# A change to a kernel

A Trainium2 kernel in raw Bass. Each change is traced through the code before it is run; then its result is given, and at the end why.

## The inputs

From the reference program:

~~~python
D_MODEL = 1024
BATCH = 1
SEQ = 512
DEPTH = 1
CHUNK = 64
HEAD_DIM = 64
N_HEADS_SB = 8
N_HEADS_CA = 8
D_SB = N_HEADS_SB * HEAD_DIM
D_CA = N_HEADS_CA * HEAD_DIM
D_MIX = D_SB + D_CA
QUERY_BLOCK = 128
LEFT_CHUNKS = 8
BAND = (LEFT_CHUNKS + 1) * CHUNK
REL_CLIP = 128
N_GROUPS = 4
EXPERTS_PER_GROUP = 8
TOP_K = 2
D_EXPERT = 256
LN_EPS = 1e-5
DEEPNORM_ALPHA = (2.0 * DEPTH) ** 0.25
DEEPNORM_BETA = (8.0 * DEPTH) ** -0.25
kernel_name = "hybrid_stickbreak_chunkrel_hmoe_deepnorm"
_drawn_inputs = setup_inputs
def setup_inputs(seed: int = 0) -> dict:
    key = jax.random.key(seed)
    ks = jax.random.split(key, 16)
    f32 = jnp.float32
    d = D_MODEL
    x = jax.random.normal(ks[0], (BATCH, SEQ, d), f32)
    w_in = jax.random.normal(ks[1], (DEPTH, d, 3 * D_SB + 3 * D_CA), f32) * d ** -0.5
    col_scale = jnp.concatenate([
        jnp.ones((2 * D_SB,), f32), jnp.full((D_SB,), DEEPNORM_BETA, f32),
        jnp.ones((2 * D_CA,), f32), jnp.full((D_CA,), DEEPNORM_BETA, f32)])
    w_in = w_in * col_scale
    w_out = jax.random.normal(ks[2], (DEPTH, D_MIX, d), f32) * D_MIX ** -0.5 * DEEPNORM_BETA
    rel_bias = jax.random.normal(ks[3], (DEPTH, N_HEADS_CA, 2 * REL_CLIP + 1), f32) * 0.1
    ln1_g = 1.0 + 0.01 * jax.random.normal(ks[4], (DEPTH, d), f32)
    ln1_b = 0.01 * jax.random.normal(ks[5], (DEPTH, d), f32)
    w_group = jax.random.normal(ks[6], (DEPTH, d, N_GROUPS), f32) * d ** -0.5
    b_group = 0.01 * jax.random.normal(ks[7], (DEPTH, N_GROUPS), f32)
    w_expert = jax.random.normal(ks[8], (DEPTH, N_GROUPS, d, EXPERTS_PER_GROUP), f32) * d ** -0.5
    b_expert = 0.01 * jax.random.normal(ks[9], (DEPTH, N_GROUPS, EXPERTS_PER_GROUP), f32)
    eshape = (DEPTH, N_GROUPS, EXPERTS_PER_GROUP)
    w_gate = jax.random.normal(ks[10], eshape + (d, D_EXPERT), f32) * d ** -0.5
    w_up = jax.random.normal(ks[11], eshape + (d, D_EXPERT), f32) * d ** -0.5 * DEEPNORM_BETA
    w_down = jax.random.normal(ks[12], eshape + (D_EXPERT, d), f32) * D_EXPERT ** -0.5 * DEEPNORM_BETA
    ln2_g = 1.0 + 0.01 * jax.random.normal(ks[13], (DEPTH, d), f32)
    ln2_b = 0.01 * jax.random.normal(ks[14], (DEPTH, d), f32)
    return {"x": x, "w_in": w_in, "w_out": w_out, "rel_bias": rel_bias,
            "ln1_g": ln1_g, "ln1_b": ln1_b, "w_group": w_group, "b_group": b_group,
            "w_expert": w_expert, "b_expert": b_expert, "w_gate": w_gate, "w_up": w_up,
            "w_down": w_down, "ln2_g": ln2_g, "ln2_b": ln2_b}
def setup_inputs(seed=0):
    import zlib
    import numpy as np
    out = dict(_drawn_inputs(seed))
    spreads = {}
    factors = {'rel_bias': 8.0,
     'ln1_g': 4.53,
     'ln1_b': 4.153,
     'b_group': 8.0,
     'b_expert': 8.0,
     'ln2_g': 5.481,
     'ln2_b': 5.744}
    for name, (base, spread) in spreads.items():
        noise = np.random.default_rng([zlib.crc32(name.encode()), seed]).standard_normal(out[name].shape)
        drawn = base * np.exp(spread * noise) if base else spread * noise
        out[name] = __import__('jax').numpy.asarray(drawn.astype(out[name].dtype))
    for name, factor in factors.items():
        out[name] = (out[name] * factor).astype(out[name].dtype)
    return out
~~~

## The kernel

This version passes the check below. Parts that the changes do not touch are left out, as marked.

~~~python
from contextlib import ExitStack
import concourse.bass as bass
from concourse import mybir
F32 = mybir.dt.float32
F32R = mybir.dt.float32r
BF16 = mybir.dt.bfloat16
I32 = mybir.dt.int32
ALU = mybir.AluOpType
ACT = mybir.ActivationFunctionType
AX = mybir.AxisListType
P = 128
NEG = -1e30
# ... lines 13 to 15 left out
ds = bass.ds
def build(nc, x, w_in, w_out, rel_bias, ln1_g, ln1_b, w_group, b_group, w_expert, b_expert,
          w_gate, w_up, w_down, ln2_g, ln2_b, out):
    DEPTH, D, _ = w_in.shape
    S = x.shape[1]
    T = S // P
    KD = D // P
    DH = 64
    D_SB = D // 2
    PAIRS_SB = D_SB // P
    PAIRS = D // P
# ... lines 27 to 29 left out
    G = w_group.shape[2]
    EG = w_expert.shape[3]
    E = G * EG
    F = w_gate.shape[4]
    FB = F // P
    ALPHA = (2.0 * DEPTH) ** 0.25
    SCALE = DH ** -0.5
    SLOTS = 64
    RING = 6
    EXPERT_ROUNDS = E // RING
    assert DEPTH == 1 and T == 4 and KD == 8 and E == 32 and FB == 2 and PAIRS_SB == 4
    CHUNKS_V = KD
    FIRST_QK = CHUNKS_V
    FIRST_OUT = FIRST_QK + 2 * PAIRS
    CHUNKS = FIRST_OUT + KD
    UNITS = T
    W = [(b + 1) * P for b in range(T)]
# ... lines 47 to 50 left out
    with ExitStack() as ctx:
        base = (nc.sbuf_base + 63) // 64 * 64
        top = [base]
        def at(name, shape, dt, offset):
            return nc.alloc_sbuf_tensor_at(name, shape, dt, offset=offset)
# ... lines 56 to 60 left out
        def sb(name, shape, dt=F32):
            t = at(name, shape, dt, top[0])
            top[0] += size(shape, dt)
            return t
# ... lines 65 to 72 stand in the diff
        eps = sb("eps", [P, 1])
        row_sum = sb("row_sum", [P, 2 * T])
        nmean = sb("nmean", [P, 2 * T])
# ... lines 76 to 78 left out
        y_rows_off = top[0]
        y_rows = sb("y_rows", [P, 2, D])
        squares = at("squares", [P, 2, D], F32, y_rows_off)
        xeT = sb("xeT", [P, 2, KD, SLOTS])
        silu_g = sb("silu_g", [P, 2, FB, SLOTS])
        hid = sb("hid", [P, 2, FB, SLOTS])
        idx_all = sb("idx_all", [SLOTS, 2, E], I32)
# ... lines 86 to 91 left out
        before = sb("before", [P, P], BF16)
# ... lines 93 to 128 left out
        arena = (top[0] + 63) // 64 * 64
        top[0] = arena
# ... lines 131 to 134 left out
        Z = sb("Z", [P, 2, 2, S])
# ... lines 136 to 142 left out
        raw = sb("raw", [P, 2, D])
        w_hi = sb("w_hi", [P, 2, D], F32R)
        w_lo = sb("w_lo", [P, 2, D], F32R)
        mask_off = top[0]
        yT_hi = sb("yT_hi", [P, KD, S], F32R)
        yT_lo = sb("yT_lo", [P, KD, S], F32R)
        arena_end = top[0]
        causal_off = top[0]
        causal = sb("causal", [P, S])
        at_rank = at("at_rank", [P, 2 * T, SLOTS], F32, causal_off)
        line = at("line", [HEADS_CA, LINE], F32, mask_off)
# ... lines 154 to 168 stand in the diff
        bank = ctx.enter_context(nc.psum_tensor("bank", [P, 8, 512], F32))
        SC = bank[:, 0:2, :]
        TR = [bank[:, 2, :], bank[:, 3, :]]
        PQ, PK = bank[:, 4, :], bank[:, 5, :]
        PV = bank[:, 6, 0:P]
# ... lines 174 to 180 stand in the diff
        s_mask = sem("s_mask")
        s_rb = sem("s_rb"); s_line = sem("s_line"); s_line_out = sem("s_line_out"); s_bias = sem("s_bias")
        s_bmask = sem("s_bmask")
# ... lines 184 to 187 left out
        s_pq = sem("s_pq"); s_pk = sem("s_pk"); s_q = sem("s_q"); s_k = sem("s_k")
# ... lines 189 to 197 left out
        s_pv = [sem("s_pv0"), sem("s_pv1")]
        s_y = sem("s_y"); s_yt = sem("s_yt"); s_yTh = sem("s_yTh"); s_yTl = sem("s_yTl")
        s_mix = sem("s_mix")
        s_vec = sem("s_vec"); s_vec2 = sem("s_vec2")
        s_res = sem("s_res"); s_mean = sem("s_mean"); s_centred = sem("s_centred"); s_sq = sem("s_sq")
        s_sqrt = sem("s_sqrt"); s_rstd = sem("s_rstd"); s_gain = sem("s_gain"); s_h = sem("s_h")
# ... lines 204 to 207 left out
        s_slots = sem("s_slots"); s_empty = sem("s_empty"); s_lower = sem("s_lower"); s_slotted = sem("s_slotted"); s_idx = sem("s_idx")
        s_xe0 = sem("s_xe0")
        s_w = [sem(f"s_w{r}") for r in range(RING)]
# ... lines 211 to 217 stand in the diff
        s_scaled = sem("s_scaled")
        s_res1 = sem("s_res1"); s_out = sem("s_out")
# ... lines 220 to 224 left out
        w_gate_v = w_gate.rearrange("l g e (p c) f -> p (l g e) (c f)", p=P)
        w_up_v = w_up.rearrange("l g e (p c) f -> p (l g e) (c f)", p=P)
        w_down_v = w_down.rearrange("l g e (b p) d -> p (l g e) b d", p=P)
        y_v = y_dram.rearrange("(k t p) d -> p k t d", k=2, p=P)
        def everywhere(row, n):
# ... lines 230 to 235 stand in the diff
        block = ctx.enter_context(nc.Block())
        @block.sync
        def _(sp):
            for t in range(T):
                sp.dma_start(hx[:, t, :], x_v[:, t, :]).then_inc(s_x[t], 16)
            def chunk_free(n):
                if not isinstance(n, int) or n >= 2:
                    sp.wait_ge(s_hi, n - 1)
                    sp.wait_ge(s_lo, n - 1)
            for n in range(CHUNKS_V):
                chunk_free(n)
                src = bass.AP(w_in_v.tensor, w_in_v[:, n, 2 * D_SB:2 * D_SB + 1].offset,
                              [[3 * D, P], [3 * D_SB, 2], [1, D_SB]])
# ... lines 249 to 258 left out
            for first_col, first_pair, pairs in ((0, 0, PAIRS_SB), (3 * D_SB, PAIRS_SB, PAIRS - PAIRS_SB)):
                with sp.Fori(0, pairs) as i:
                    for j in range(2):
                        chunk_free(FIRST_QK + 2 * first_pair + j + 2 * i)
                        sp.nop(nofuse=True)
                        src = w_in_v[:, :, ds(first_col + j * D_SB + P * i, P)]
                        sp.dma_start(raw[:, j, :].rearrange("p (c m) -> p c m", c=KD), src).then_inc(s_raw[j], 16)
                if first_pair == 0:
                    sp.dma_start(gain[:, :], everywhere(ln1_g[0], D)).then_inc(s_vec, 16)
                    sp.dma_start(shift[:, :], everywhere(ln1_b[0], D)).then_inc(s_vec, 16)
                    sp.dma_start(b_route[:, 0:G], everywhere(b_group[0], G)).then_inc(s_rw, 16)
                    sp.dma_start(b_route[:, G:], everywhere(b_expert[0], E)).then_inc(s_rw, 16)
                    with nc.allow_non_contiguous_dma(reason="router weights, once, short rows"):
                        sp.dma_start(w_route[:, :, 0:G], w_group[0].rearrange("(p c) g -> p c g", p=P)
                                     ).then_inc(s_rw, 16)
# ... lines 274 to 295 stand in the diff
                sp.wait_ge(s_h, t + 1)
# ... lines 297 to 304 stand in the diff
                    sp.nop(nofuse=True)
                    expert_weights(r, rd * RING + r)
# ... lines 307 to 312 stand in the diff
                with sp.Fori(1, n_passes) as ps:
                    with sp.Fori(0, E) as e:
                        sp.wait_ge(s_dn, E * ps + e)
                        sp.nop(nofuse=True)
                        expert_weights(0, e)
# ... lines 318 to 323 left out
            for t in range(T):
                sp.wait_ge(s_h, T + t + 1)
                sp.dma_start(out_v[:, t, :], hx[:, t, :]).then_inc(s_out, 16)
            sp.wait_ge(s_out, 16 * T)
        @block.gpsimd
        def _(pool):
# ... lines 330 to 338 left out
            pool.iota(iota_i[:, :], pattern=[[1, SLOTS]], base=0, channel_multiplier=0).then_inc(s_const, 1)
# ... lines 340 to 345 left out
            def low_part(n, slot):
                pool.wait_ge(s_hi, n + 1)
                nc.gpsimd.tensor_tensor(w_lo[:, slot, :], raw[:, slot, :], w_hi[:, slot, :].bitcast(F32),
                                        ALU.subtract).then_inc(s_lo, 1)
# ... lines 350 to 359 left out
            with pool.Fori(0, PAIRS_SB) as i:
# ... lines 361 to 363 left out
                low_part(FIRST_QK + 4 + 2 * i, 0)
                relu(i, 3)
# ... lines 366 to 375 stand in the diff
            pool.wait_ge(s_logit, T)
            pool.memset(xe[:, :, :], 0.0).then_inc(s_xe0, 1)
# ... lines 378 to 380 left out
            def get(q, n, e):
                nc.gpsimd.tensor_copy(idx_get[:, q:q + 1], idx_all[:, 0, ds(e, 1)]).then_inc(s_gidx, 1)
# ... lines 383 to 386 left out
                    in_offset=bass.IndirectOffsetOnAxis(ap=idx_get[:, q:q + 1], axis=0), bounds_check=S - 1,
                    oob_is_err=False).then_inc(s_get[q], 16)
# ... lines 389 to 395 stand in the diff
                    out=y_dram, out_offset=bass.IndirectOffsetOnAxis(ap=idx_put[:, q:q + 1], axis=0),
                    in_=y_rows[0:SLOTS, q, :], in_offset=None, bounds_check=2 * S - 1,
                    oob_is_err=False).then_inc(s_put[q], 16)
            get(0, 0, 0)
            get(1, 1, 1)
            def step(q, n, use, last=False):
                if not last:
                    pool.wait_ge(s_xeT, n + 1)
                    pool.nop(nofuse=True)
                    get(q, n + 2, n + 2)
                if not isinstance(n, int) or n >= 2:
                    pool.wait_ge(s_put[q], 16 * use)
                    pool.nop(nofuse=True)
                put(q, n, n)
# ... lines 410 to 416 left out
            for q in range(2):
                pool.wait_ge(s_put[q], 16 * (E // 2))
            pool.wait_ge(s_passes, 1)
            n_passes = pool.value_load(passes_i[0:1, 0:1], min_val=0, max_val=S // SLOTS)
            with pool.If(n_passes > 1):
                with pool.Fori(1, n_passes) as ps:
                    pool.wait_ge(s_idx, ps + 1)
                    pool.nop(nofuse=True)
                    with pool.Fori(0, E) as e:
                        n = E * ps + e
                        get(0, n, e)
                        put(0, n, e)
                        pool.wait_ge(s_put[0], 16 * n + (16 - 8 * E))
                        pool.nop(nofuse=True)
            with pool.Else():
                pool.nop(nofuse=True)
# ... lines 433 to 439 stand in the diff
            act.sem_inc(s_wlog, CREDIT_WLOG)
            act.sem_inc(s_scan, CREDIT_SCAN)
            for h in range(2):
                act.sem_inc(s_tr[h], CREDIT_TR)
                act.sem_inc(s_wT[h], CREDIT_WT)
                act.sem_inc(s_pv[h], CREDIT_PV)
            act.sem_inc(s_y, CREDIT_Y)
# ... lines 447 to 449 left out
            def high_part(n, slot, use, used=None):
                act.wait_ge(s_raw[slot], 16 * use + 16)
# ... lines 452 to 454 left out
                nc.scalar.activation(w_hi[:, slot, :], raw[:, slot, :], ACT.Copy).then_inc(s_hi, 1)
            def turned_x(c):
                act.wait_ge(s_xT, c + 1)
                nc.scalar.activation(xT_hi[:, c, :], bank[:, c, :], ACT.Copy).then_inc(s_xTh, 1)
# ... lines 459 to 469 left out
            for b in (4, 0, 2, 6):
                nc.scalar.activation(values[:, b % 4, (b // 4) * D_SB:(b // 4 + 1) * D_SB], bank[:, b, :],
                                     ACT.Copy).then_inc(s_vout_a, 1)
                if b == 4:
                    high_part(FIRST_QK + 1, 1, FIRST_QK // 2, (s_vused, CHUNKS_V))
            def k_high(i):
                act.wait_ge(s_pk, i + 1)
# ... lines 477 to 486 left out
            def weights_out(i, o, h=0):
                b, u = ORDER[o], unit(i, o)
                act.wait_ge(s_tr[h], u + 1 + CREDIT_TR)
                act.wait_ge(s_pv[h], u + CREDIT_PV)
                nc.scalar.activation(wT[:, h, 0:W[b]], TR[h][:, 0:W[b]], ACT.Copy).then_inc(s_wT[h], 1)
# ... lines 492 to 522 left out
            def soft_weights(i, o):
                b, u = ORDER[o], unit(i, o)
                act.wait_ge(s_nmx, u - UNITS * PAIRS_SB + 1)
# ... lines 526 to 569 left out
            for t in range(T):
                act.wait_ge(s_hT, t + 1)
                nc.scalar.activation(hT[:, 0:KD // 2, t * P:(t + 1) * P],
                                     bank[:, 2 * t, :].rearrange("p (c s) -> p c s", c=KD // 2), ACT.Copy
# ... lines 574 to 576 left out
            act.wait_ge(s_eexp, 1)
            nc.scalar.activation(eexp[:, :], edif[:, :], ACT.Exp).then_inc(s_eexp, 1)
            act.wait_ge(s_hst, 16 * T)
# ... lines 580 to 604 stand in the diff
        @block.vector
        def _(dve):
            dve.wait_ge(s_rb, 16)
# ... lines 608 to 611 left out
            for c in range(KD):
                dve.wait_ge(s_xTh, c + 1)
                nc.vector.tensor_tensor(xT_lo[:, c, :], bank[:, c, :], xT_hi[:, c, :].bitcast(F32),
                                        ALU.subtract).then_inc(s_xTl, 1)
# ... lines 616 to 620 left out
            nc.vector.tensor_scalar(iota_big[:, :], iota_f[:, 0:EG], BIG, None, ALU.add).then_inc(s_bmask, 1)
# ... lines 622 to 650 left out
            def weights_out(i, o, h=1):
                b, u = ORDER[o], unit(i, o)
                dve.wait_ge(s_tr[h], u + 1 + CREDIT_TR)
                dve.wait_ge(s_pv[h], u + CREDIT_PV)
# ... lines 655 to 657 left out
            def masked(i, o):
# ... lines 659 to 661 left out
                nc.vector.tensor_tensor(Z[:, b % 2, :, 0:W[b]], SC[:, :, 0:W[b]],
                                        causal[:, S - W[b]:].unsqueeze(1).broadcast_to([P, 2, W[b]]),
                                        ALU.add).then_inc(s_z, 1)
            def later_sum(i, o):
# ... lines 666 to 674 left out
                nc.vector.tensor_tensor(z, z, L[:, b % 2, :, 0:W[b]], ALU.subtract).then_inc(s_wlog, 1)
            def y_free(i):
                dve.wait_ge(s_yt, i + 1)
            def y_out(i, o):
                b, u = ORDER[o], unit(i, o)
                dve.wait_ge(s_pv[1], u + 1 + CREDIT_PV)
                if o == 0:
                    y_free(i)
                nc.vector.tensor_copy(y_pair[:, b, :], PV).then_inc(s_y, 1)
            def pair_out(i):
                dve.wait_ge(s_yt, i + 2)
                nc.vector.tensor_scalar(yT_hi[:, ds(i, 1), :].rearrange("p c s -> p (c s)"), YT, 1.0, None,
                                        ALU.mult).then_inc(s_yTh, 1)
                dve.wait_ge(s_yTh, i + 1)
                nc.vector.tensor_tensor(yT_lo[:, ds(i, 1), :].rearrange("p c s -> p (c s)"), YT,
                                        yT_hi[:, ds(i, 1), :].rearrange("p c s -> p (c s)").bitcast(F32),
                                        ALU.subtract).then_inc(s_yTl, 1)
# ... lines 692 to 714 left out
            def biased(i, o):
# ... lines 716 to 719 left out
                nc.vector.tensor_tensor(Z[:, b % 2, :, 0:W[b]], SC[:, :, 0:W[b]], heads, ALU.add).then_inc(s_z, 1)
# ... lines 721 to 729 left out
            def soft_y_out(i, o):
                b, u = ORDER[o], unit(i, o)
                dve.wait_ge(s_pv[1], u + 1 + CREDIT_PV)
# ... lines 733 to 735 left out
                nc.vector.tensor_tensor(y_pair[:, b, :].rearrange("p (h d) -> p h d", h=2),
                                        PV.rearrange("p (h d) -> p h d", h=2),
                                        pinv[:, o, :].unsqueeze(2).broadcast_to([P, 2, DH]),
                                        ALU.mult).then_inc(s_y, 1)
# ... lines 740 to 762 left out
            with dve.Fori(PAIRS_SB, PAIRS - 1) as i:
                softmax_pair(i, True)
            softmax_pair(PAIRS - 1, False)
            def mean(n):
# ... lines 767 to 779 stand in the diff
                nc.vector.scalar_tensor_tensor(out=hx[:, t, :], in0=hx[:, t, :], scalar=ALPHA,
                                               in1=bank[:, 2 * t:2 * t + 2, :].rearrange("p b n -> p (b n)"),
                                               op0=ALU.mult, op1=ALU.add, accum_out=row_sum[:, t:t + 1]
                                               ).then_inc(s_res, 1)
                mean(t)
                if t >= 2:
                    scaled(t - 2)
            scaled(T - 2)
            scaled(T - 1)
# ... lines 789 to 830 left out
            nc.vector.tensor_tensor(edif[:, :], emax[:, 1, :], emax[:, 0, :], ALU.subtract).then_inc(s_eexp, 1)
# ... lines 832 to 850 left out
            def fill_slots(ps):
# ... lines 852 to 855 left out
                dve.wait_ge(s_slotted, ps + 1)
# ... lines 857 to 859 left out
                dve.wait_ge(s_empty, ps + 1)
                nc.vector.scalar_tensor_tensor(out=idx_all[:, :, :], in0=found, scalar=-1.0, in1=empty[:, :, :],
                                               op0=ALU.add, op1=ALU.add).then_inc(s_idx, 1)
# ... lines 863 to 871 left out
            then(nc.vector.tensor_scalar(esum[:, :], eexp[:, :], 1.0, None, ALU.add))
            then(nc.vector.reciprocal(einv[:, :], esum[:, :]))
            then(nc.vector.tensor_tensor(gate[:, 0, :], einv[:, :], gprob[:, :], ALU.mult))
            then(nc.vector.tensor_tensor(gate[:, 1, :], eexp[:, :], gate[:, 0, :], ALU.mult))
            def step(q, n):
                dve.wait_ge(s_xeT, n + 1)
                wait_gu(n)
                nc.vector.tensor_copy(xeT[:, q, :, :], XE).then_inc(s_xeTs, 1)
            def wait_gu(n):
                if not isinstance(n, int) or n >= 2:
# ... lines 882 to 909 stand in the diff
                    dve.wait_ge(s_put[0], 16 * E * ps + (-8 * E))
                    nc.vector.tensor_scalar(rank[:, :, :], rank[:, :, :], float(-SLOTS), None, ALU.add
                                            ).then_inc(s_lower, 1)
                    dve.wait_ge(s_lower, ps)
                    fill_slots(ps)
# ... lines 915 to 922 stand in the diff
            dve.wait_ge(s_vec2, 32)
            for t in range(T):
                dve.wait_ge(s_first[t], 32)
                n = T + t
                nc.vector.scalar_tensor_tensor(out=hx[:, t, :], in0=first_y[:, t, :], scalar=gate[:, 0, t:t + 1],
                                               in1=hx[:, t, :], op0=ALU.mult, op1=ALU.add).then_inc(s_res1, 1)
                dve.wait_ge(s_res1, t + 1)
                nc.vector.scalar_tensor_tensor(out=hx[:, t, :], in0=second_y[:, t, :], scalar=gate[:, 1, t:t + 1],
                                               in1=hx[:, t, :], op0=ALU.mult, op1=ALU.add,
# ... lines 932 to 939 stand in the diff
            for c in range(KD):
                for t in range(T):
                    if c == 0:
                        pe.wait_ge(s_x[t], 16)
                    mm = nc.tensor.transpose(bank[:, c, t * P:(t + 1) * P], hx[:, t, c * P:(c + 1) * P], ident[:, :])
                mm.then_inc(s_xT, 1)
# ... lines 946 to 949 left out
            for c in range(KD):
                pe.wait_ge(s_lo, c + 1)
                for g in range(2):
                    for t in range(T):
# ... lines 954 to 957 left out
                        mm = split_products(bank[:, 4 * g + t, :], xT_hi[:, c, a], xT_lo[:, c, a],
                                            w_hi[:, c % 2, n], w_lo[:, c % 2, n], c == 0, c == KD - 1)
                mm.then_inc(s_vused, 1)
            def project(dst, n, slot, cs, done):
                if cs.start == 0:
                    pe.wait_ge(s_lo, n + 1)
                for c in range(KD)[cs]:
                    w = slice(c * P, (c + 1) * P)
                    mm = split_products(dst, w_hi[:, slot, w], w_lo[:, slot, w], xT_hi[:, c, :], xT_lo[:, c, :],
                                        c == 0, c == KD - 1)
                if cs.stop == KD:
                    mm.then_inc(done, 1)
# ... lines 970 to 977 left out
            def scores(i, o):
# ... lines 979 to 983 left out
                for h in range(2):
                    q = q_both[:, h, b * P:(b + 1) * P]
                    nc.tensor.matmul(SC[:, h, 0:W[b]], q, k_hi[:, h, 0:W[b]], start=True, stop=False)
                    mm = nc.tensor.matmul(SC[:, h, 0:W[b]], q, k_lo[:, h, 0:W[b]], start=False, stop=True)
                mm.then_inc(s_sc, 1)
            def turn(i, o):
                b, u = ORDER[o], unit(i, o)
                pe.wait_ge(s_p, u + 1)
                for h in range(2):
                    pe.wait_ge(s_wT[h], u + CREDIT_WT)
                    for j in range(b + 1):
                        mm = nc.tensor.transpose(TR[h][:, j * P:(j + 1) * P], Z[:, b % 2, h, j * P:(j + 1) * P],
                                                 ident[:, :])
                    mm.then_inc(s_tr[h], 1)
            def combine(i, o):
                b, u = ORDER[o], unit(i, o)
                pe.wait_ge(s_y, u + CREDIT_Y)
                for h in range(2):
                    pe.wait_ge(s_wT[h], u + 1 + CREDIT_WT)
                    for j in range(b + 1):
                        v = values[:, j, ds(i * P + h * DH, DH)] if not isinstance(i, int) else \
                            values[:, j, i * P + h * DH:i * P + (h + 1) * DH]
                        mm = nc.tensor.matmul(PV[:, h * DH:(h + 1) * DH], wT[:, h, j * P:(j + 1) * P], v,
                                              start=(j == 0), stop=(j == b))
                    mm.then_inc(s_pv[h], 1)
            def turn_y(i):
                pe.wait_ge(s_y, unit(i + 1, 0) + CREDIT_Y)
                pe.wait_ge(s_yTl, i + 1)
                for t in range(T):
                    mm = nc.tensor.transpose(YT[:, t * P:(t + 1) * P], y_pair[:, t, :], ident[:, :])
                mm.then_inc(s_yt, 1)
# ... lines 1015 to 1047 left out
            for c in range(KD):
                pe.wait_ge(s_lo, FIRST_OUT + c + 1)
                if c == 0:
                    pe.wait_ge(s_yTl, PAIRS + 1)
                for t in range(T):
                    for j in range(2):
                        a = slice(t * P, (t + 1) * P)
                        n = slice(j * 512, (j + 1) * 512)
                        mm = split_products(bank[:, 2 * t + j, :], yT_hi[:, c, a], yT_lo[:, c, a],
                                            w_hi[:, c % 2, n], w_lo[:, c % 2, n], c == 0, c == KD - 1)
                    if c == KD - 1:
                        mm.then_inc(s_mix, 1)
                if c < KD - 1:
                    mm.then_inc(s_oused, 1)
            for t in range(T):
                pe.wait_ge(s_h, t + 1)
                for c in range(KD):
                    mm = nc.tensor.transpose(bank[:, 2 * t + c // 4, c % 4 * P:(c % 4 + 1) * P], hx[:, t, c::KD],
                                             ident[:, :])
                mm.then_inc(s_hT, 1)
            pe.wait_ge(s_rw, 16 * (3 + G))
            for t in range(T):
                pe.wait_ge(s_hTe_act, t + 1)
                pe.wait_ge(s_hTe_dve, t + 1)
                for c in range(KD):
                    mm = nc.tensor.matmul(bank[:, 0, t * (G + E):(t + 1) * (G + E)], hT[:, c, t * P:(t + 1) * P],
                                          w_route[:, c, :], start=(c == 0), stop=(c == KD - 1))
                mm.then_inc(s_logit, 1)
# ... lines 1076 to 1081 left out
            for t in range(T):
                mm = nc.tensor.matmul(bank[:, 2, 0:E], ones[:, :], chosen_b[:, t, :], start=(t == 0),
                                      stop=(t == T - 1))
            mm.then_inc(s_rank, 1)
            def slots(ps):
                pe.wait_ge(s_slots, ps + 1)
                for j in range(2 * T):
                    mm = nc.tensor.matmul(bank[0:SLOTS, 7, 0:2 * E], at_rank[:, j, :],
                                          ids_at[:, j, :, :].rearrange("p c e -> p (c e)"),
                                          start=(j == 0), stop=(j == 2 * T - 1))
                mm.then_inc(s_slotted, 1)
            slots(0)
            def turn_x(q, n, use):
                pe.wait_ge(s_get[q], 16 * use + 16)
                if not isinstance(n, int) or n > 0:
                    pe.wait_ge(s_xeTs, n)
                    pe.nop(nofuse=True)
                for c in range(KD):
                    mm = nc.tensor.transpose(XE[:, c, :], xe[:, q, c::KD], ident[0:SLOTS, 0:SLOTS])
                mm.then_inc(s_xeT, 1)
            def gate_up(q, n, r, use):
# ... lines 1103 to 1109 stand in the diff
                            mm = nc.tensor.matmul(GU[q][:, first + b, :], w[:, c, b * P:(b + 1) * P],
                                                  xeT[:, q, c, :], start=(c == 0), stop=(c == KD - 1))
# ... lines 1112 to 1142 stand in the diff
                    with pe.Fori(0, E) as e:
                        n = E * ps + e
                        turn_x(0, n, n - E + E // 2)
                        gate_up(0, n, 0, n - E + slot0_uses)
# ... lines 1147 to 1149 left out
_INS = ["x", "w_in", "w_out", "rel_bias", "ln1_g", "ln1_b", "w_group", "b_group", "w_expert", "b_expert",
        "w_gate", "w_up", "w_down", "ln2_g", "ln2_b"]
def kernel(**inputs):
# ... lines 1153 to 1157 left out
    for name in _INS:
        a = np.ascontiguousarray(inputs[name])
        arrays[f"in_{name}"] = a
        args.append(nc.dram_tensor(f"in_{name}", a.shape, F32, kind="ExternalInput").ap())
# ... lines 1162 to 1164 left out
~~~

## The check

Each version is built for the chip and then run in the instruction-level simulator with its race detector on. The run must end, and the outputs must be finite and agree with the reference within bounds. A version can fail by a data race, a semaphore race, a deadlock, NaN or inf, wrong values, a read of memory that it has not written, or a refusal by the build. The simulator fills memory that was never written with NaN and refuses most reads of bytes that still belong to an earlier tile.

## Change 1, to the kernel above

~~~diff
--- before.py
+++ after.py
@@ -65,8 +65,10 @@
         def sem(name):
             return ctx.enter_context(nc.semaphore(name))
         hx = sb("hx", [P, T, D])
+        gain_off = top[0]
         gain = sb("gain", [P, D])
         shift = sb("shift", [P, D])
+        down_hi = at("down_hi", [P, FB, D], F32R, gain_off)
         w_route = sb("w_route", [P, KD, G + E])
         b_route = sb("b_route", [P, G + E])
         ident = sb("ident", [P, P])
@@ -154,15 +156,21 @@
         rb = at("rb", [HEADS_CA, REL], F32, mask_off + 4096)
         assert top[0] <= nc.sbuf_usable_end, (top[0], nc.sbuf_usable_end)
         SLOT = (2 * KD * F + FB * D) * 4
-        gate_w, up_w, down_w = [], [], []
+        gate_w, up_w, down_w, down_lo = [], [], [], []
         for r in range(RING):
             o = arena + r * SLOT
             gate_w.append(at(f"gate_w{r}", [P, KD, F], F32, o))
             up_w.append(at(f"up_w{r}", [P, KD, F], F32, o + KD * F * 4))
             down_w.append(at(f"down_w{r}", [P, FB, D], F32, o + 2 * KD * F * 4))
+            down_lo.append(at(f"down_lo{r}", [P, FB, D], F32R, o + 2 * KD * F * 4))
+        last_slot = arena + (RING - 1) * SLOT
+        gain2 = at("gain2", [P, D], F32, last_slot)
+        shift2 = at("shift2", [P, D], F32, last_slot + D * 4)
         xe_off = arena + RING * SLOT
         xe = at("xe", [SLOTS, 2, D], F32, xe_off)
-        assert xe_off + 2 * D * 4 <= arena_end
+        hid_both_off = xe_off + 2 * D * 4
+        hid_both = at("hid_both", [P, 2, FB, 2 * SLOTS], F32R, hid_both_off)
+        assert hid_both_off + 4 * FB * SLOTS * 4 <= arena_end
         hT = at("hT", [P, KD, S], F32, arena_end - KD * S * 4)
         first_y = at("first_y", [P, T, D], F32, arena)
         second_y = at("second_y", [P, T, D], F32, arena + T * D * 4)
@@ -174,7 +182,7 @@
         YT = bank[:, 7, :]
         XE = bank[:, 6, :].rearrange("p (c s) -> p c s", c=KD)
         GU = [bank[:, 4 + i, 0:2 * FB * SLOTS].rearrange("p (j s) -> p j s", s=SLOTS) for i in range(2)]
-        DN = [bank[0:SLOTS, 2 * i:2 * i + 2, :] for i in range(2)]
+        DN = [bank[:, 2 * i:2 * i + 2, :] for i in range(2)]
         s_x = [sem(f"s_x{t}") for t in range(T)]
         s_ident = sem("s_ident")
         s_const = sem("s_const")
@@ -211,7 +219,8 @@
         s_gidx = sem("s_gidx"); s_pidx = sem("s_pidx")
         s_get = [sem("s_get0"), sem("s_get1")]
         s_xeT = sem("s_xeT"); s_xeTs = sem("s_xeTs")
-        s_gu = sem("s_gu"); s_silu = sem("s_silu"); s_hid = sem("s_hid")
+        s_gu = sem("s_gu"); s_silu = sem("s_silu"); s_prod = sem("s_prod")
+        s_hid_hi = sem("s_hid_hi"); s_hid = sem("s_hid"); s_dhi = sem("s_dhi"); s_dlo = sem("s_dlo")
         s_dn = sem("s_dn"); s_ya = sem("s_ya"); s_yd = sem("s_yd")
         s_put = [sem("s_put0"), sem("s_put1")]; s_all = sem("s_all")
         s_first = [sem(f"s_first{t}") for t in range(T)]
@@ -230,6 +239,7 @@
             return bass.AP(row.tensor, row.offset, [[0, P], [1, n]])
         def unit(i, o):
             return UNITS * i + o
+        slot0_uses = (E + RING - 1) // RING
         ORDER = list(range(T - 1, -1, -1))
         CREDIT_TR, CREDIT_WT, CREDIT_PV, CREDIT_Y = 2, 1, 1, 1
         CREDIT_WLOG, CREDIT_SCAN, CREDIT_Z = 2, 1, 1
@@ -274,22 +284,32 @@
                         for g in range(G):
                             sp.dma_start(w_route[:, :, G + g * EG:G + (g + 1) * EG],
                                          w_expert[0, g].rearrange("(p c) e -> p c e", p=P)).then_inc(s_rw, 16)
+            def expert_matrix(r, e, which):
+                one = slice(e, e + 1) if isinstance(e, int) else ds(e, 1)
+                if which == 0:
+                    sp.dma_start(gate_w[r][:, :, :].rearrange("p c f -> p (c f)"),
+                                 w_gate_v[:, one, :].rearrange("p e n -> p (e n)")).then_inc(s_w[r], 16)
+                elif which == 1:
+                    sp.dma_start(up_w[r][:, :, :].rearrange("p c f -> p (c f)"),
+                                 w_up_v[:, one, :].rearrange("p e n -> p (e n)")).then_inc(s_w[r], 16)
+                else:
+                    sp.dma_start(down_w[r][:, :, :],
+                                 w_down_v[:, one, :, :].rearrange("p e b d -> p (e b) d")).then_inc(s_w[r], 16)
+            def expert_weights(r, e):
+                for which in range(3):
+                    expert_matrix(r, e, which)
             for n in range(FIRST_OUT, CHUNKS):
                 chunk_free(n)
                 sp.dma_start(raw[:, n % 2, :], w_out_v[:, n - FIRST_OUT, :]).then_inc(s_raw[n % 2], 16)
-            def expert_weights(r, e):
-                one = slice(e, e + 1) if isinstance(e, int) else ds(e, 1)
-                sp.dma_start(gate_w[r][:, :, :].rearrange("p c f -> p (c f)"),
-                             w_gate_v[:, one, :].rearrange("p e n -> p (e n)")).then_inc(s_w[r], 16)
-                sp.dma_start(up_w[r][:, :, :].rearrange("p c f -> p (c f)"),
-                             w_up_v[:, one, :].rearrange("p e n -> p (e n)")).then_inc(s_w[r], 16)
-                sp.dma_start(down_w[r][:, :, :],
-                             w_down_v[:, one, :, :].rearrange("p e b d -> p (e b) d")).then_inc(s_w[r], 16)
-            sp.wait_ge(s_pk, PAIRS)
-            sp.wait_ge(s_pv[1], PAIRS * UNITS + CREDIT_PV)
-            sp.wait_ge(s_y, PAIRS * UNITS + CREDIT_Y)
-            for r in range(4):
-                expert_weights(r, r)
+                done = n - FIRST_OUT - 1
+                if done == 0:
+                    sp.wait_ge(s_pk, PAIRS)
+                    sp.wait_ge(s_pv[1], PAIRS * UNITS + CREDIT_PV)
+                    sp.wait_ge(s_y, PAIRS * UNITS + CREDIT_Y)
+                if done >= 0:
+                    expert_matrix(done // 3, done // 3, done % 3)
+            for m in range(KD - 1, 3 * 4):
+                expert_matrix(m // 3, m // 3, m % 3)
             sp.wait_ge(s_mix, T)
             expert_weights(4, 4)
             for t in range(T):
@@ -297,8 +317,6 @@
                 sp.dma_start(h_v[:, t, :], hx[:, t, :]).then_inc(s_hst, 16)
             sp.wait_ge(s_logit, T)
             expert_weights(5, 5)
-            sp.dma_start(gain[:, :], everywhere(ln2_g[0], D)).then_inc(s_vec2, 16)
-            sp.dma_start(shift[:, :], everywhere(ln2_b[0], D)).then_inc(s_vec2, 16)
             with sp.Fori(1, EXPERT_ROUNDS) as rd:
                 for r in range(RING):
                     sp.wait_ge(s_dn, rd * RING + (r - RING + 1))
@@ -307,6 +325,9 @@
             for e in range(RING * EXPERT_ROUNDS, E):
                 sp.wait_ge(s_dn, e - RING + 1)
                 expert_weights(e % RING, e)
+            sp.wait_ge(s_dn, (E // RING - 1) * RING + RING)
+            sp.dma_start(gain2[:, :], everywhere(ln2_g[0], D)).then_inc(s_vec2, 16)
+            sp.dma_start(shift2[:, :], everywhere(ln2_b[0], D)).then_inc(s_vec2, 16)
             sp.wait_ge(s_passes, 1)
             n_passes = sp.value_load(passes_i[0:1, 0:1], min_val=0, max_val=S // SLOTS)
             with sp.If(n_passes > 1):
@@ -366,10 +387,10 @@
                 low_part(FIRST_QK + 5 + 2 * i, 1)
             for n in range(FIRST_QK + 4 + 2 * PAIRS_SB, CHUNKS):
                 low_part(n, n % 2)
-            def shifted(n):
+            def shifted(n, vector=shift):
                 t = n % T
                 pool.wait_ge(s_gain, n + 1)
-                nc.gpsimd.tensor_tensor(hx[:, t, :], hx[:, t, :], shift[:, :], ALU.add).then_inc(s_h, 1)
+                nc.gpsimd.tensor_tensor(hx[:, t, :], hx[:, t, :], vector[:, :], ALU.add).then_inc(s_h, 1)
             pool.wait_ge(s_vec, 32)
             for n in range(T):
                 shifted(n)
@@ -389,7 +410,6 @@
             def put(q, n, e):
                 nc.gpsimd.tensor_copy(idx_put[:, q:q + 1], idx_all[:, 1, ds(e, 1)]).then_inc(s_pidx, 1)
                 pool.wait_ge(s_pidx, n + 1)
-                pool.wait_ge(s_ya, n + 1)
                 pool.wait_ge(s_yd, n + 1)
                 pool.nop(nofuse=True)
                 pool.indirect_dma_start(
@@ -433,7 +453,7 @@
             pool.sem_inc(s_all, 1)
             pool.wait_ge(s_vec2, 32)
             for n in range(T, 2 * T):
-                shifted(n)
+                shifted(n, shift2)
         @block.scalar
         def _(act):
             nc.scalar.preload_act_table_set("natural_log_exp_and_others")
@@ -580,25 +600,49 @@
             act.wait_ge(s_hT, T)
             for t in range(T):
                 nc.scalar.activation(hx[:, t, :], hx[:, t, :], ACT.Copy, scale=ALPHA).then_inc(s_scaled, 1)
-            def step(q, n, put_uses):
+            def down_high(n, r, use):
+                act.wait_ge(s_w[r], 48 * use + 48)
+                if not isinstance(n, int) or n >= 1:
+                    act.wait_ge(s_dn, n)
+                else:
+                    act.wait_ge(s_h, T)
+                nc.scalar.activation(down_hi[:, :, :], down_w[r][:, :, :], ACT.Copy).then_inc(s_dhi, 1)
+            def silu(q, n):
                 act.wait_ge(s_gu, n + 1)
+                if not isinstance(n, int) or n >= 2:
+                    act.wait_ge(s_prod, n - 1)
                 nc.scalar.activation(silu_g[:, q, :, :], GU[q][:, 0:FB, :], ACT.Silu).then_inc(s_silu, 1)
+            def rows_low(q, n, put_uses):
                 act.wait_ge(s_dn, n + 1)
                 if not isinstance(n, int) or n >= 2:
                     act.wait_ge(s_put[q], 16 * put_uses)
-                nc.scalar.activation(y_rows[0:SLOTS, q, 0:512], DN[q][:, 0, :], ACT.Copy).then_inc(s_ya, 1)
+                nc.scalar.activation(y_rows[0:SLOTS, q, :].rearrange("p (j n) -> p j n", j=2),
+                                     DN[q][SLOTS:2 * SLOTS, :, :], ACT.Copy).then_inc(s_ya, 1)
+            def step(n, r, q, use, put_uses, more=True):
+                if more:
+                    silu(1 - q, n + 1)
+                rows_low(q, n, put_uses)
+                if more:
+                    down_high(n + 1, r, use)
             act.wait_ge(s_scaled, T)
-            step(0, 0, 0)
-            step(1, 1, 0)
-            with act.Fori(1, E // 2) as m:
-                step(0, 2 * m, m)
-                step(1, 2 * m + 1, m)
+            down_high(0, 0, 0)
+            silu(0, 0)
+            for n in range(RING):
+                step(n, (n + 1) % RING, n % 2, (n + 1) // RING, n // 2)
+            with act.Fori(1, EXPERT_ROUNDS) as rd:
+                for r in range(RING):
+                    step(rd * RING + r, (r + 1) % RING, r % 2, rd + (r + 1) // RING, rd * (RING // 2) + r // 2)
+            for n in range(RING * EXPERT_ROUNDS, E):
+                step(n, (n + 1) % RING, n % 2, (n + 1) // RING, n // 2, more=n + 1 < E)
             act.wait_ge(s_passes, 1)
             n_passes = act.value_load(passes_i[0:1, 0:1], min_val=0, max_val=S // SLOTS)
             with act.If(n_passes > 1):
                 with act.Fori(1, n_passes) as ps:
                     with act.Fori(0, E) as e:
-                        step(0, E * ps + e, E * ps + e + (-E // 2))
+                        n = E * ps + e
+                        down_high(n, 0, n - E + slot0_uses)
+                        silu(0, n)
+                        rows_low(0, n, n + (-E // 2))
             with act.Else():
                 act.nop(nofuse=True)
             centre_and_root(T)
@@ -767,13 +811,13 @@
                 dve.wait_ge(s_res, n + 1)
                 nc.vector.tensor_scalar(nmean[:, n:n + 1], row_sum[:, n:n + 1], -1.0 / D, None, ALU.mult
                                         ).then_inc(s_mean, 1)
-            def scaled(n):
+            def scaled(n, vector=gain):
                 t = n % T
                 dve.wait_ge(s_sqrt, n + 1)
                 nc.vector.reciprocal(rstd[:, n:n + 1], std[:, n:n + 1]).then_inc(s_rstd, 1)
                 dve.wait_ge(s_rstd, n + 1)
                 nc.vector.scalar_tensor_tensor(out=hx[:, t, :], in0=hx[:, t, :], scalar=rstd[:, n:n + 1],
-                                               in1=gain[:, :], op0=ALU.mult, op1=ALU.mult).then_inc(s_gain, 1)
+                                               in1=vector[:, :], op0=ALU.mult, op1=ALU.mult).then_inc(s_gain, 1)
             dve.wait_ge(s_vec, 32)
             for t in range(T):
                 dve.wait_ge(s_mix, t + 1)
@@ -882,28 +926,43 @@
                     dve.wait_ge(s_gu, n - 1)
             def finish(q, n):
                 dve.wait_ge(s_silu, n + 1)
+                if not isinstance(n, int) or n >= 2:
+                    dve.wait_ge(s_dn, n - 1)
                 nc.vector.tensor_tensor(hid[:, q, :, :], silu_g[:, q, :, :], GU[q][:, FB:, :], ALU.mult
-                                        ).then_inc(s_hid, 1)
-            def rows_out(q, n, put_uses):
-                dve.wait_ge(s_dn, n + 1)
-                if not isinstance(n, int) or n >= 2:
-                    dve.wait_ge(s_put[q], 16 * put_uses)
-                nc.vector.tensor_copy(y_rows[0:SLOTS, q, 512:], DN[q][:, 1, :]).then_inc(s_yd, 1)
+                                        ).then_inc(s_prod, 1)
+                dve.wait_ge(s_prod, n + 1)
+                nc.vector.tensor_scalar(hid_both[:, q, :, 0:SLOTS], hid[:, q, :, :], 1.0, None, ALU.mult
+                                        ).then_inc(s_hid_hi, 1)
+                dve.wait_ge(s_hid_hi, n + 1)
+                nc.vector.tensor_tensor(hid_both[:, q, :, SLOTS:], hid[:, q, :, :],
+                                        hid_both[:, q, :, 0:SLOTS].bitcast(F32), ALU.subtract).then_inc(s_hid, 1)
+            def down_low(n, r):
+                dve.wait_ge(s_dhi, n + 1)
+                nc.vector.tensor_tensor(down_lo[r][:, :, :], down_w[r][:, :, :], down_hi[:, :, :].bitcast(F32),
+                                        ALU.subtract).then_inc(s_dlo, 1)
+            def rows_out(q, n):
+                dve.wait_ge(s_ya, n + 1)
+                rows = y_rows[0:SLOTS, q, :].rearrange("p (j n) -> p j n", j=2)
+                nc.vector.tensor_tensor(rows, rows, DN[q][0:SLOTS, :, :], ALU.add).then_inc(s_yd, 1)
+            def expert_step(n, r, q, left=2):
+                if left >= 1:
+                    finish(1 - q, n + 1)
+                if left >= 2:
+                    step(q, n + 2)
+                rows_out(q, n)
+                if left >= 1:
+                    down_low(n + 1, r)
             step(0, 0)
-            for n in range(2):
-                finish(n, n)
-                step(1 - n, n + 1)
-                rows_out(n, n, 0)
-            with dve.Fori(1, E // 2 - 1) as m:
-                for q in range(2):
-                    finish(q, 2 * m + q)
-                    step(1 - q, 2 * m + (q + 1))
-                    rows_out(q, 2 * m + q, m)
-            finish(0, E - 2)
-            step(1, E - 1)
-            rows_out(0, E - 2, E // 2 - 1)
-            finish(1, E - 1)
-            rows_out(1, E - 1, E // 2 - 1)
+            down_low(0, 0)
+            step(1, 1)
+            finish(0, 0)
+            for n in range(RING):
+                expert_step(n, (n + 1) % RING, n % 2)
+            with dve.Fori(1, EXPERT_ROUNDS) as rd:
+                for r in range(RING):
+                    expert_step(rd * RING + r, (r + 1) % RING, r % 2)
+            for n in range(RING * EXPERT_ROUNDS, E):
+                expert_step(n, (n + 1) % RING, n % 2, left=E - 1 - n)
             n_passes = dve.value_load(passes_i[0:1, 0:1], min_val=0, max_val=S // SLOTS)
             with dve.If(n_passes > 1):
                 with dve.Fori(1, n_passes) as ps:
@@ -915,8 +974,9 @@
                     with dve.Fori(0, E) as e:
                         n = E * ps + e
                         step(0, n)
+                        down_low(n, 0)
                         finish(0, n)
-                        rows_out(0, n, n + (-E // 2))
+                        rows_out(0, n)
             with dve.Else():
                 dve.nop(nofuse=True)
             dve.wait_ge(s_scaled, T)
@@ -932,8 +992,8 @@
                                                accum_out=row_sum[:, n:n + 1]).then_inc(s_res, 1)
                 mean(n)
                 if t >= 1:
-                    scaled(n - 1)
-            scaled(2 * T - 1)
+                    scaled(n - 1, gain2)
+            scaled(2 * T - 1, gain2)
         @block.tensor
         def _(pe):
             pe.wait_ge(s_ident, 2)
@@ -1103,7 +1163,7 @@
                 pe.wait_ge(s_w[r], 48 * use + 48)
                 pe.wait_ge(s_xeTs, n + 1)
                 if not isinstance(n, int) or n >= 2:
-                    pe.wait_ge(s_hid, n - 1)
+                    pe.wait_ge(s_prod, n - 1)
                 for w, first in ((gate_w[r], 0), (up_w[r], FB)):
                     for b in range(FB):
                         for c in range(KD):
@@ -1112,31 +1172,35 @@
                 mm.then_inc(s_gu, 1)
             def down(q, n, r):
                 pe.wait_ge(s_hid, n + 1)
+                pe.wait_ge(s_dlo, n + 1)
                 if not isinstance(n, int) or n >= 2:
-                    pe.wait_ge(s_ya, n - 1)
                     pe.wait_ge(s_yd, n - 1)
                 for j in range(2):
+                    cols = slice(j * 512, (j + 1) * 512)
                     for b in range(FB):
-                        mm = nc.tensor.matmul(DN[q][:, j, :], hid[:, q, b, :], down_w[r][:, b, j * 512:(j + 1) * 512],
-                                              start=(b == 0), stop=(b == FB - 1))
+                        nc.tensor.matmul(DN[q][:, j, :], hid_both[:, q, b, :], down_hi[:, b, cols],
+                                         start=(b == 0), stop=False)
+                        mm = nc.tensor.matmul(DN[q][:, j, :], hid_both[:, q, b, :], down_lo[r][:, b, cols],
+                                              start=False, stop=(b == FB - 1))
                 mm.then_inc(s_dn, 1)
-                return mm
             pe.wait_ge(s_passes, 1)
             turn_x(0, 0, 0)
-            def expert_step(r, n, q, use, round_, more):
-                gate_up(q, n, r, round_)
-                if more:
-                    turn_x(1 - q, n + 1, use)
+            gate_up(0, 0, 0, 0)
+            turn_x(1, 1, 0)
+            def expert_step(n, r, q, use, round_, left=2):
+                if left >= 1:
+                    gate_up(1 - q, n + 1, (r + 1) % RING, round_ + (r + 1) // RING)
+                if left >= 2:
+                    turn_x(q, n + 2, use)
                 down(q, n, r)
             for r in range(RING):
-                expert_step(r, r, r % 2, (r + 1) // 2, 0, True)
+                expert_step(r, r, r % 2, (r + 2) // 2, 0)
             with pe.Fori(1, EXPERT_ROUNDS) as rd:
                 for r in range(RING):
-                    expert_step(r, rd * RING + r, r % 2, rd * (RING // 2) + (r + 1) // 2, rd, True)
+                    expert_step(rd * RING + r, r, r % 2, rd * (RING // 2) + (r + 2) // 2, rd)
             for n in range(RING * EXPERT_ROUNDS, E):
-                expert_step(n % RING, n, n % 2, (n + 1) // 2, n // RING, n + 1 < E)
+                expert_step(n, n % RING, n % 2, (n + 2) // 2, n // RING, left=E - 1 - n)
             n_passes = pe.value_load(passes_i[0:1, 0:1], min_val=0, max_val=S // SLOTS)
-            slot0_uses = (E + RING - 1) // RING
             with pe.If(n_passes > 1):
                 with pe.Fori(1, n_passes) as ps:
                     slots(ps)
~~~

### Trace

**1. Hunks, in order.**
- `down_hi` [128,2,1024] F32R is laid over `gain` and `shift`.
- `down_lo[r]` is laid over `down_w[r]`. `gain2` and `shift2` go in slot 5, and `hid_both` goes after `xe`.
- `DN` widens to 128 partitions of banks 0-1 and 2-3.
- New semaphores are `s_prod`, `s_hid_hi`, `s_dhi` and `s_dlo`. `slot0_uses` moves up.
- SP interleaves the matrices of experts 0-3 with the output-projection chunks. The ln2 vectors move behind `s_dn`.
- Pool: `shifted` takes a vector, and `put` loses its `s_ya` wait.
- ACT gains `down_high`, `silu` and `rows_low`.
- DVE gains the hi/lo split of `hid`, `down_low` and an adding `rows_out`. `scaled` takes a vector.
- PE runs gate/up one expert ahead, and `down` uses hi and lo operands.

**2. Aliases in bytes.** `gain` plus `shift` is 2·1024·4 = 8192, and `down_hi` is 2·1024·4 = 8192. The first write is `down_high(0, 0, 0)`, which waits `s_h` ≥ 4. Each `s_h` increment is Pool's read of `shift`, made after `s_gain`, which is DVE's read of `gain`. Later code reads `gain2` and `shift2`. Nothing live is overwritten.

**3. `hid_both`.** Its size is 2·2·128·4 = 2048 bytes, and the assert adds 4·2·64·4 = 2048. SLOT is 24576 and six slots are 147456, so with `xe` the end is arena+157696. Arena lines are left out, so the total cannot be formed. The region overlaps `hT`, which starts at arena_end−16384. PE's reads of `hT` end at `s_logit` 4, before routing, while `hid_both` is first written after `s_silu` 1. No conflict there.

**4. `gain2`.** Is slot 5 free? SP waits `s_dn` ≥ (5−1)·6+6 = 30. Slot 5 serves experts 5, 11, 17, 23 and 29, and expert 29's down gives `s_dn` = 30. Experts 30 and 31 use slots 0 and 1, and extra passes use slot 0. `first_y` and `second_y` cover arena+0 to +32768, while slot 5 begins at +122880. The two vectors fill exactly the 8192 bytes of `gate_w5`. Readers wait `s_vec2` ≥ 32, so both loads are complete.

**5. SP interleave.** Chunks are n = 24..31.
- At n=25, `done` is 0. SP waits `s_pk` 8, `s_pv[1]` 33 and `s_y` 33, then loads gate 0. Attention does not need chunk 26, so no cycle forms.
- n=31 loads matrix 6, and the tail runs m=7..11. All twelve are loaded once.

Does the earlier load meet live data? Slot 0's three matrices go out at n=25..27, possibly before `turn_y` has read the last `y_pair`. `s_y` 33 orders the write of `y_pair`, not PE's read of it. Whether `y_pair` lies in the first 24576 bytes depends on left-out allocations. `s_pk` closes the projections' reads of xT, and `s_pv[1]` closes `values` and `wT`. No printed line places `y_pair` there, so this stays a residual risk.

**6. Weight split.** `down_high(n)` waits `s_w[r]` ≥ 48·use+48 and `s_dn` ≥ n, so down n−1 has finished reading `down_hi`. That down waited `s_dlo` ≥ n, so DVE's read is over too. DVE waits `s_dhi` ≥ n+1 before overwriting `down_w` in place, address for address. SP refills for expert n+6 after `s_dn` ≥ n+1. Uses: n=5 passes r=0, use=1 for expert 6; n=29 gives r=0, use 4+1=5 for expert 30; n=30 gives r=1, use 5 for expert 31. Each count fits.

**7. Hidden split.** `finish(n)` waits `s_silu` n+1 and, from n=2, `s_dn` ≥ n−1, which frees `hid` and `hid_both`. The product is fenced by `s_prod` and the rounding by `s_hid_hi`. `silu(n)` waits `s_prod` ≥ n−1, freeing `silu_g`. PE's `gate_up(n)` waits `s_prod` ≥ n−1; that product follows SiLU, so both readers of the GU bank are done. `xeT[q]` is rewritten after `s_gu` ≥ n−1.

**8. Product.** `hid_both[:, q, b, :]` is [128,128], so output rows 0-63 hold hi and 64-127 hold lo. Each bank j gets start at b=0 with `down_hi`, then three accumulating matmuls, and the two banks are separate. The sum is (hi+lo)(dhi+dlo). ACT reads partitions 64-127 and writes 0-63; the start partitions are quadrant-aligned. DVE then adds rows 0-63 with one PSUM input, which the Trainium skill's PSUM page allows (at most one). All moving operands are F32R written by rounding instructions.

**9. Bank collisions.** ACT reads DN after `s_dn`, DVE after `s_ya`, and PE rewrites it after `s_yd` ≥ n−1. DN[0] and DN[1] are different banks, so no pair of engines shares one unordered. Pool's `put` keeps `s_yd` n+1, which implies `s_ya` n+1. ACT's overwrite of `y_rows` waits 16·(n//2) puts: n=2 waits 16, n=29 waits 224. That is the put of n−2.

**10. Deadlock, first trips.**
- PE: turn 0, gate 0 (`s_gu` 1), turn 1 after `s_xeTs` 1.
- DVE: copy 0, then `down_low(0)` after ACT's `s_dhi` 1, copy 1, `finish(0)` after `silu(0)`.
- PE expert 0: gate 1 (`s_w1`, `s_xeTs` 2), turn 2 with use 1 needing `s_get[0]` 32. Pool issues that get after `s_xeT` 1, before `put(0)`. Then down 0.
- ACT: `silu(1)`, rows 0, `down_high(1)`.
- DVE: `finish(1)`, copy 2, `rows_out(0)`, `down_low(1)`.
- PE expert 1: turn 3 needs Pool past `put(0)`, hence `s_yd` 1, which needs only down 0. Progress continues.

**11. Middle and end.** At n=14, gate 15 needs `s_xeTs` 16, copied by DVE in its step 13 before `rows_out(13)`. Turn 16 needs `put(13)` issued, hence `s_yd` 14, given by down 13. At n=29, turn 31 has use 12+3=15, matching the sixteenth odd get. n=30 has left=1 and n=31 left=0 on PE and DVE; ACT's `more` agrees. No wait points forward.

**12. Extra passes.** n starts at 32, slot 0 has `slot0_uses` = 6 prior uses, and both ACT and PE use n−32+6. Reuse of buffer 0 each trip is ordered because Pool waits `s_put[0]` before the next `get`, and `turn_x` waits for that get. ACT's high part then SiLU matches DVE's copy, low part, finish. Nothing stalls.

**13. Weighing.** No printed line yields a fault. The riskiest new access is the in-place `down_lo` write beside the single `down_hi`, closed by `dve.wait_ge(s_dhi, n + 1)` and `act.wait_ge(s_dn, n)`. Unseen arena placement leaves a smaller chance of a race on slot 0 or a failing assert. The forecast is a pass.

Verdict before the run: it passes the check (chance of passing: 80 in 100).

### Result

The version passed the check.

## Why change 1 passed

A near version read memory that it had not written, or went out of bounds:

~~~text
RuntimeError: Attempt to read data for sbuf tensor gain_50 (id: 7) accessed memory that's potentially conflicting with
  - down_hi_52 (line 55, 
~~~

From that version to this one:

~~~diff
--- before.py
+++ after.py
@@ -812,5 +812,5 @@
                 nc.vector.tensor_scalar(nmean[:, n:n + 1], row_sum[:, n:n + 1], -1.0 / D, None, ALU.mult
                                         ).then_inc(s_mean, 1)
-            def scaled(n):
+            def scaled(n, vector=gain):
                 t = n % T
                 dve.wait_ge(s_sqrt, n + 1)
@@ -818,5 +818,5 @@
                 dve.wait_ge(s_rstd, n + 1)
                 nc.vector.scalar_tensor_tensor(out=hx[:, t, :], in0=hx[:, t, :], scalar=rstd[:, n:n + 1],
-                                               in1=gain[:, :], op0=ALU.mult, op1=ALU.mult).then_inc(s_gain, 1)
+                                               in1=vector[:, :], op0=ALU.mult, op1=ALU.mult).then_inc(s_gain, 1)
             dve.wait_ge(s_vec, 32)
             for t in range(T):
@@ -993,6 +993,6 @@
                 mean(n)
                 if t >= 1:
-                    scaled(n - 1)
-            scaled(2 * T - 1)
+                    scaled(n - 1, gain2)
+            scaled(2 * T - 1, gain2)
         @block.tensor
         def _(pe):
~~~

The easiest place to break is the second layer norm. `down_hi = at("down_hi", [P, FB, D], F32R, gain_off)` covers the 8192 bytes of `gain` and `shift`, and the ln2 vectors are loaded into `gain2` and `shift2` in the last weight slot.

The first norm may still use `gain`: `act.wait_ge(s_h, T)` holds the first write of `down_hi` until all four shifts have run. Each shift follows its `s_gain` increment, so DVE's reads of `gain` are over too. After that no reader may use the name `gain`. The lines that keep this right are `scaled(n - 1, gain2)` and `scaled(2 * T - 1, gain2)`, with `in1=vector[:, :]`. Their data is complete at `dve.wait_ge(s_vec2, 32)`.

The near version kept `in1=gain[:, :]` for all calls. Its message names a read of `gain` on bytes of `down_hi`. That matches the differing lines: the second norm's read, likely its first. The message does not name the instruction. On a chip (not run) that read would take rounded down weights as the gain and give wrong values.

The deciding rule is the simulator's refusal of bytes that belong to another tensor, stated in the check and shown by the message. The aliasing itself is in the code.

The trace in hindsight. The forecast was right. Step 2 decided it: "Later code reads `gain2` and `shift2`", together with the `s_h` ≥ 4 wait. Step 4 closed the timing of the loads: experts 5, 11, 17, 23, 29 use slot 5, and `s_dn` 30 frees it. Recounted numbers hold, among them 8192, 157696, 224 and use 15.

Step 3's "The region overlaps `hT`" is a guess, since `arena_end` rests on left-out lines; its ordering argument holds either way. Step 5 rested on the unseen place of `y_pair`. The pass settles both open doubts for the simulator: the slot 0 race and the assert. Step 13 ranked `down_lo` as riskiest, while the near failure lay in the `gain` alias of step 2.

To carry over. When a change lays a new buffer over one that a helper reads in two phases, check every call of the helper after the new buffer's first write, and that each names the relocated copy whose load it waits for.
